# A change to a kernel

A Trainium2 kernel in Tile. Each change is traced through the code before it is run; then its result is given, and at the end why.

## The inputs

From the reference program:

~~~python
D_MODEL = 1024
BATCH = 1
SEQ = 1024
DEPTH = 1
NSA_HEADS = 8
NSA_KV_GROUPS = 2
NSA_HEAD_DIM = 64
CMP_BLOCK = 32
CMP_STRIDE = 16
CMP_HIDDEN = 128
SEL_BLOCK = 64
SEL_TOPK = 8
WINDOW = 512
Q_BLOCK = 128
GLA_HEADS = 4
GLA_DK = 64
GLA_DV = 128
GLA_CHUNK = 64
GLA_LOWRANK = 16
GLA_TAU = 16.0
D_FF = 2816
EPS = 1e-6
NEG_INF = -1e30
FORCE = 1e9
NSA_Q_W = NSA_HEADS * NSA_HEAD_DIM
NSA_KV_W = NSA_KV_GROUPS * NSA_HEAD_DIM
GLA_K_W = GLA_HEADS * GLA_DK
GLA_V_W = GLA_HEADS * GLA_DV
D_MIX = NSA_Q_W + GLA_V_W
IN_SPLITS = (NSA_Q_W, NSA_KV_W, NSA_KV_W, NSA_KV_W, NSA_KV_W, NSA_KV_W, NSA_KV_W, NSA_HEADS * 3, GLA_K_W, GLA_K_W, GLA_V_W, GLA_V_W, GLA_LOWRANK)
D_IN_PROJ = sum(IN_SPLITS)
kernel_name = 'nsa_gla_macaron_hybrid'
_drawn_inputs = setup_inputs
def setup_inputs(seed: int = 0) -> dict:
    key = jax.random.key(seed)
    ks = jax.random.split(key, 24)
    f32 = jnp.float32
    def nrm(k, shape, scale):
        return jax.random.normal(k, shape, f32) * scale
    def gain(k, n):
        return 1.0 + 0.02 * jax.random.normal(k, (DEPTH, n), f32)
    L = DEPTH
    return {
        'x': nrm(ks[0], (BATCH, SEQ, D_MODEL), 1.0),
        'ffn1_norm': gain(ks[1], D_MODEL),
        'ffn1_w_gate': nrm(ks[2], (L, D_MODEL, D_FF), D_MODEL ** -0.5),
        'ffn1_w_up': nrm(ks[3], (L, D_MODEL, D_FF), D_MODEL ** -0.5),
        'ffn1_w_down': nrm(ks[4], (L, D_FF, D_MODEL), D_FF ** -0.5),
        'mix_norm': gain(ks[5], D_MODEL),
        'w_in': nrm(ks[6], (L, D_MODEL, D_IN_PROJ), D_MODEL ** -0.5),
        'nsa_pe_k': nrm(ks[7], (L, CMP_BLOCK, NSA_HEAD_DIM), 0.02),
        'nsa_w1_k': nrm(ks[8], (L, CMP_BLOCK * NSA_HEAD_DIM, CMP_HIDDEN), (CMP_BLOCK * NSA_HEAD_DIM) ** -0.5),
        'nsa_w2_k': nrm(ks[9], (L, CMP_HIDDEN, NSA_HEAD_DIM), CMP_HIDDEN ** -0.5),
        'nsa_pe_v': nrm(ks[10], (L, CMP_BLOCK, NSA_HEAD_DIM), 0.02),
        'nsa_w1_v': nrm(ks[11], (L, CMP_BLOCK * NSA_HEAD_DIM, CMP_HIDDEN), (CMP_BLOCK * NSA_HEAD_DIM) ** -0.5),
        'nsa_w2_v': nrm(ks[12], (L, CMP_HIDDEN, NSA_HEAD_DIM), CMP_HIDDEN ** -0.5),
        'gla_w_a2': nrm(ks[13], (L, GLA_LOWRANK, GLA_K_W), GLA_LOWRANK ** -0.5),
        'gla_b_a': nrm(ks[14], (L, GLA_K_W), 0.1),
        'gla_norm': gain(ks[15], GLA_DV),
        'w_out': nrm(ks[16], (L, D_MIX, D_MODEL), D_MIX ** -0.5),
        'ffn2_norm': gain(ks[17], D_MODEL),
        'ffn2_w_gate': nrm(ks[18], (L, D_MODEL, D_FF), D_MODEL ** -0.5),
        'ffn2_w_up': nrm(ks[19], (L, D_MODEL, D_FF), D_MODEL ** -0.5),
        'ffn2_w_down': nrm(ks[20], (L, D_FF, D_MODEL), D_FF ** -0.5),
        'final_norm': 1.0 + 0.02 * jax.random.normal(ks[21], (D_MODEL,), f32),
    }
def setup_inputs(seed=0):
    import zlib
    import numpy as np
    out = dict(_drawn_inputs(seed))
    spreads = {}
    factors = {'ffn1_norm': 5.148,
     'mix_norm': 3.223,
     'nsa_pe_k': 200.0,
     'nsa_pe_v': 200.0,
     'gla_b_a': 3.404,
     'gla_norm': 21.069,
     'ffn2_norm': 29.276,
     'final_norm': 20.714}
    for name, (base, spread) in spreads.items():
        noise = np.random.default_rng([zlib.crc32(name.encode()), seed]).standard_normal(out[name].shape)
        drawn = base * np.exp(spread * noise) if base else spread * noise
        out[name] = __import__('jax').numpy.asarray(drawn.astype(out[name].dtype))
    for name, factor in factors.items():
        out[name] = (out[name] * factor).astype(out[name].dtype)
    return out
~~~

## The kernel

This version passes the check below. Parts that the changes do not touch are left out, as marked.

~~~python
from contextlib import ExitStack
import concourse.bass as bass
import concourse.tile as tile
from concourse import mybir
F32 = mybir.dt.float32
R32 = mybir.dt.float32r
BF = mybir.dt.bfloat16
I32 = mybir.dt.int32
AF = mybir.ActivationFunctionType
OP = mybir.AluOpType
AX = mybir.AxisListType
PSUM = bass.MemoryType.PSUM
D = 1024
T = 1024
KT = 8
FT = 22
EPS = 1e-6
NEG = -1e30
EARLY = (4, 5, 6, 7, 0, 1, 2, 3)
SLOT = (0, 1, 0, 1, 2, 3, 0, 1)
ORDER = [(b, g) for b in range(8) for g in range(2)]
SCR = (3, 0)
LAST = ((0, 512), (512, 768), (768, 1024))
HF = (1, 0)
EQ = ((0, 0), (0, 1), (1, 0), (2, 0), (1, 1))
PRE, APART, DELAY, QUAD, LA, LB, LC, LD, SD, SE, AHEAD, QM, PA, PB, Y1, Y2, TB, CD, CE, CF, YY, WF, NY = 2, 8, 8, 2, 1, 2, 2, 3, 0, 2, 3, 0, 6, 6, 4, 1, 3, 0, 0, 0, 8, 5, 0
# ... lines 27 to 32 stand in the diff
        self.ctx, self.tc, self.nc = ctx, tc, tc.nc
        self.ins, self.out, self.dbg = ins, out, dbg
        nc = self.nc
        pool = lambda name, bufs=1, **kw: ctx.enter_context(tc.tile_pool(name=name, bufs=bufs, **kw))
        self.const = pool("const")
        self.ident = self.const.tile([128, 128], F32, name="ident")
        self.ones = self.const.tile([128, 1], F32, name="ones")
        self.gains = self.const.tile([128, 4, KT], F32, name="gains")
# ... lines 41 to 44 left out
        self.ps = pool("ps", 1, space=PSUM)
# ... lines 46 to 50 left out
        self.side, self.owed, self.turn = [], 0, False
        ctx.enter_context(tc.manual_schedule())
    def tick(self, n=1):
        for _ in range(n):
            self.settle()
            if self.owed and (self.turn or not self.side):
# ... lines 57 to 59 left out
            elif self.side:
                self.turn = True
                try:
                    next(self.side[0])
                except StopIteration:
                    self.side.pop(0)
    def drain(self):
        while self.side:
# ... lines 68 to 74 left out
        if any(w is self.wtile[i] for w, _ in self.wrest):
# ... lines 76 to 87 left out
    def open_slots(self, n, kind, side="left"):
        stack = ExitStack()
        new = []
        for i in range(n):
            pool = stack.enter_context(self.tc.tile_pool(name=f"{kind}{len(self.stacks)}_{i}", bufs=1, side=side))
# ... lines 93 to 95 left out
    def close_slots(self):
        stack, old = self.stacks.pop()
        for s in old:
            self.vacant.remove(s)
        stack.close()
    def room(self, kinds):
        return sum(s[1] in kinds for s in self.vacant)
    def take(self, kinds, name, dt=R32, shape=(128, 2, 512)):
# ... lines 104 to 110 left out
        raise ValueError(f"no slot for {name}")
    def free(self, *tiles):
        for t in tiles:
            self.vacant.append(self.home.pop(id(t))[1])
# ... lines 115 to 124 left out
    def unring(self):
        for j, e in enumerate(self.ring):
            self.vacant += e or []
            self.ring[j] = None
    def open_banks(self, pairs):
        if self.pp:
            self.pp[0].close()
        stack = ExitStack()
        self.pp = stack, stack.enter_context(self.tc.tile_pool(name="pp" + "12"[pairs], bufs=1, space=PSUM))
    def pair(self):
        return self.pp[1].tile([128, 2, 512], F32, name="pair", tag="s", bufs=2)
    def one_bank(self, i):
        return (self.ps if i < 4 else self.pp[1]).tile([128, 512], F32, name="bank", tag=f"b{i}")
    def bank(self):
        self.nbank += 1
        return self.one_bank(self.nbank % 3)
    def split(self, hi, lo, src):
        self.nc.scalar.activation(hi, src, AF.Copy)
        self.nc.vector.tensor_tensor(lo, src, hi.bitcast(F32), OP.subtract)
    def mm3(self, ps, w, x, first, last):
        mm = self.nc.tensor.matmul
        mm(ps, w[0], x[0], start=first, stop=False, skip_group_check=True)
        mm(ps, w[0], x[1], start=False, stop=False, skip_group_check=True)
        mm(ps, w[1], x[0], start=False, stop=last, skip_group_check=True)
# ... lines 149 to 177 left out
    def squares(self, st, x, ts, k, eng, first="acc"):
# ... lines 179 to 182 left out
        elif n == 1 and first == "acc":
            sq = self.nt.tile([128, 512], F32, name="acc", bufs=1)
        else:
            sq = self.nt.tile([128, 512], F32, name=first if n == 1 else "sq")
# ... lines 187 to 193 left out
    def total(self, st, eng):
        acc, last = st["sums"]
        eng.tensor_tensor(acc, acc, last, OP.add)
        st["sums"] = [acc]
    def rms(self, st, bank=3):
# ... lines 199 to 201 left out
        ss = (self.one_bank(bank) if isinstance(bank, int) else bank[0])[:, :nt]
        for i, sq in enumerate(sums):
            for tt in range(nt):
                nc.tensor.matmul(ss[:, tt:tt + 1], sq[:, tt * 128:tt * 128 + 128], self.ones, start=(i == 0 and tt == 0),
                                 stop=(i == len(sums) - 1 and tt == nt - 1), skip_group_check=True)
# ... lines 207 to 213 left out
        st["rb"] = (self.one_bank(bank) if isinstance(bank, int) else bank[1])[:, :nt * 128]
# ... lines 215 to 218 left out
    def norm(self, st, x, h, which, half, bank=3, inplace=False, wait=0, pace=1):
# ... lines 220 to 222 left out
        for _ in range(1 + wait):
# ... lines 224 to 249 left out
    def combine(self, x, B, std, pace=1):
        nc = self.nc
        lo, hi = slice(0, 512), slice(512, T)
# ... lines 253 to 267 left out
        for name, k0, ts in (("T2", 4, hi), ("T3", 0, hi), ("T1", 0, lo), ("T4", 4, lo)):
# ... lines 269 to 287 left out
    def ffn(self, w, B, rb, std, late, load, raws, hooks):
        nc = self.nc
        S, V, G, W, X, Y, Z, Q, L = [], {}, [], {}, {}, {}, {}, {}, {}
        todo, seq, sets = [], [], [(2 - 2 * std) % 3]
        HK = FT // 2
# ... lines 293 to 334 left out
        def product(f, q, b, bank, first, last, post=None, keep=False):
            def mm():
# ... lines 337 to 341 left out
                for k in range(4):
                    ks = slice(k * 128, k * 128 + 128)
# ... lines 344 to 378 left out
        def plain(f, half):
# ... lines 380 to 397 left out
            def bank(m):
                if (f, half) not in Q:
                    Q[f, half] = banks2()
                if half and m and f not in L:
                    L[f] = self.take("TA", "l", F32)
                    send(L[f][:, 0], bd[1][f])
                return Q[f, half][m]
# ... lines 405 to 411 left out
        def strassen(f):
            def pair():
                if f not in X:
                    X[f], Y[f] = [self.one_bank((f - FT) % 2 * 2 + i) for i in range(2)]
                    partner(f)
                return X[f]
# ... lines 418 to 533 left out
        def second(q, k):
            one = q in (1, 6, 5, 3)
            half, og = {1: (0, 0), 2: (0, 0), 6: (0, 1), 7: (1, 1), 5: (1, 1), 4: (0, 1), 3: (1, 0)}[q]
            ts = slice(half * 512, half * 512 + 512)
            def mm(js, ks, cs=slice(0, 512)):
                if one not in banks:
                    banks[one] = [self.one_bank(i) for i in ((0, 1, 6, 7) if one else (2, 3, 4, 5))]
                for j in js:
                    for k in ks:
                        a, b, o = a2[q, k], b2[q, k], slice(j * 128, j * 128 + 128)
                        self.mm3(banks[one][j][:, cs], (a[:, 0, o], a[:, 1, o]), (b[:, 0, cs], b[:, 1, cs]),
                                 q in (1, 2, 7) and k == 0, k == HK - 1)
                        self.tick()
            def done(ks):
                for k in ks:
                    self.free(a2.pop((q, k)), b2.pop((q, k)))
            def store(j, cs=slice(0, 512)):
                ot, tc = og * 4 + j, slice(ts.start + cs.start, ts.start + cs.stop)
                nc.vector.scalar_tensor_tensor(x_[0][:, ot, tc], banks[one][j][:, cs], 0.25, x_[0][:, ot, tc],
                                               op0=OP.mult, op1=OP.add)
                if q in (2, 3, 4, 5):
                    hooks["post"](tc, ot)
# ... lines 556 to 561 left out
            last = range(HK - 4, HK)
            if q != 3 or k < last[0]:
                seq.append((("2", q, k), make, whole, (lambda: [store(j) for j in range(4)]) if k == HK - 1 else None))
                return
            seq.append((("2", q, k), make, lambda: None, None))
            if k == HK - 1:
                for cs in hooks.get("parts", (slice(0, 512),)):
                    for j in range(4):
                        seq.append((("3", j), None, lambda j=j, cs=cs: mm((j,), last, cs),
                                    lambda j=j, cs=cs: store(j, cs)))
                seq.append((("3", 4), None, lambda: done(last), None))
# ... lines 573 to 629 left out
        def go():
            for i, (key, _, mm, post) in enumerate(seq):
# ... lines 632 to 642 left out
                if key[0] == FT - 1 and key[1] in gone:
                    self.free(*B.pop(gone[key[1]]))
# ... lines 645 to 655 left out
    def fm(self, i, cols, h, half, often=2):
        p, w = self.bank(), self.weight(i)
        for k in range(KT):
            ks = slice(k % 4 * 128, k % 4 * 128 + cols)
            wk, hk = w[k // 4], h[half][k]
            self.mm3(p[:cols], (wk[:, 0, ks], wk[:, 1, ks]), (hk[:, 0], hk[:, 1]), k == 0, k == KT - 1)
# ... lines 662 to 664 left out
    def tm(self, p, ws, n, h, i, ks=range(KT), first=True, last=True):
        half, ts = i // 4, slice(i % 4 * 128, i % 4 * 128 + 128)
        per = 1024 // n
        mm = self.nc.tensor.matmul
        for k in ks:
            c = k % per * n
            w = self.weight(ws + k // per)[c // 512]
            c = slice(c % 512, c % 512 + n)
            a, b = h[half][k][:, 0, ts], h[half][k][:, 1, ts]
            f, l = first and k == 0, last and k == KT - 1
            mm(p, a, w[:, 0, c], start=f, stop=False, skip_group_check=True)
            mm(p, a, w[:, 1, c], start=False, stop=False, skip_group_check=True)
            mm(p, b, w[:, 0, c], start=False, stop=l, skip_group_check=True)
            if k % 2:
                self.tick()
    def gates_and_decays(self, gsT, gT, gates, la, wa, w3):
        nc = self.nc
        nc.scalar.activation(w3, wa, AF.Copy)
        nc.vector.tensor_tensor(w3[64:], wa[64:], w3[64:].bitcast(F32), OP.subtract)
        pg = self.pair()[:, 0, :256].rearrange("p (i c) -> p i c", i=8)
        for i in range(8):
            nc.tensor.transpose(pg[:, i], gT[:, i * 128:i * 128 + 128], self.ident[:32, :32])
        nc.scalar.activation(gates, pg, AF.Tanh, scale=0.5)
        nc.vector.tensor_scalar(gates, gates, 0.5, 0.5, op0=OP.mult, op1=OP.add)
        yield
        zs = []
        for j in range(4):
            if j % 2 == 0:
                pair = self.pair()
            z = pair[:, j % 2].rearrange("p (i c) -> p i c", i=2)
            for i in range(2):
                c = (2 * j + i) * 128
                nc.tensor.matmul(z[:, i], gsT[:96, c:c + 128], w3, start=(i == 0), stop=(i == 1),
                                 skip_group_check=True)
            nc.scalar.activation(la[:, 2 * j:2 * j + 2], z, AF.Abs)
            zs.append(z)
            yield
        nc.scalar.activation(la, la, AF.Exp, scale=-1.0)
# ... lines 703 to 708 stand in the diff
        yield
    def gla(self, h, qk, la, gv, wr, og_dram, one, work):
        nc, tc, ins = self.nc, self.tc, self.ins
        cg = one.tile([128, 256], F32, name="cg")
        nc.gpsimd.dma_start(cg, ins["c_gla"])
        gn = one.tile([128, 128], F32, name="gn")
        nc.gpsimd.dma_start(gn, ins["gla_norm"].to_broadcast([128, 128]))
        triu, amask = cg[:, :128], cg[:, 128:].bitcast(I32)
        S = [one.tile([128, 2, 256], F32, name=f"S{i}") for i in range(2)]
# ... lines 718 to 722 left out
        def decay(i):
            ts = slice(i * 128, i * 128 + 128)
            st = D[i] = {"p": self.pair()}
            b = st["p"][:, :, :128].rearrange("p c (a t) -> p c a t", a=2)
            for pr in range(2):
                for c, cs in enumerate(rows):
                    nc.tensor.matmul(b[:, c, pr], la[cs, i, pr * 128:pr * 128 + 128], triu[cs, cs],
                                     start=(pr == 0), stop=(pr == 1), skip_group_check=True)
            return b.rearrange("p c a t -> p a c t")
        def decay2(i, b):
            ts = slice(i * 128, i * 128 + 128)
            eb = work.tile([128, 2, 128], F32, name="eb", bufs=3)
            split = lambda t: t.rearrange("p a (c t) -> p a c t", c=2)
            nc.scalar.activation(split(eb), b, AF.Exp)
            ki = work.tile([128, 2, 128], F32, name="ki")
            nc.scalar.activation(split(ki), b, AF.Exp, scale=-1.0)
            bl = work.tile([128, 2, 2, 1], F32, name="bl")
            nc.vector.tensor_copy(bl, b[:, :, :, 63:64])
            es = work.tile([128, 2, 2, 64], F32, name="es")
# ... lines 742 to 750 left out
        def scores(i, p):
            A = p[:, :, 256:].rearrange("p j (r t) -> p j r t", r=2)
            for pr in range(2):
                for j, s in enumerate(rows):
# ... lines 755 to 759 left out
        def scores2(i, A, kp):
            am = A_sb[i % 2]
            nc.vector.copy_predicated(am, amask[:, None, None, :].to_broadcast([128, 2, 2, 128]), A)
            kt = work.tile([128, 2, 128], F32, name="kt")
            nc.scalar.activation(kt, kp, AF.Copy)
            D[i].update(am=am, kt=kt)
        def update(kt, v):
            kv = self.pair().rearrange("p c (a v) -> p c a v", a=2)
            for pr in range(2):
                for c, cs in enumerate(rows):
                    nc.tensor.matmul(kv[:, c, pr], kt[cs, pr], v[cs, pr * 256:pr * 256 + 256],
                                     start=True, stop=True)
            return kv
        def inter(i, c, o, eb, kv):
            cs = slice(c * 64, c * 64 + 64)
            if i or c:
                for pr in range(2):
                    for j, s in enumerate(rows):
                        nc.tensor.matmul(o[j][cs, pr], qz[i % 2][s, pr, cs], S[c][s, pr, j * 128:j * 128 + 128],
                                         start=False, stop=(c == 1 and pr == 1), skip_group_check=True)
# ... lines 780 to 784 left out
        def finish(i, o, sg):
            og = self.nt.tile([128, 512], F32, name="acc", bufs=1).rearrange("p (h t) -> p h t", h=4)
            for j in range(2):
                nc.scalar.activation(og.rearrange("p (r j) t -> p j r t", j=2)[:, j], o[j], AF.Square)
            ss = work.tile([128, 4], F32, name="ss")
            nc.vector.tensor_reduce(ss, og, AX.X, OP.add)
            nc.vector.tensor_scalar(ss, ss, 4.0 / 128, 4.0 * EPS, op0=OP.mult, op1=OP.add)
            nc.gpsimd.tensor_tensor(ss, ss, self.mhalf, OP.pow)
            og = self.nt.tile([128, 512], F32, name="sq").rearrange("p (h t) -> p h t", h=4)
            for hd in range(4):
                nc.vector.scalar_tensor_tensor(og[:, hd], o[hd % 2][:, hd // 2], ss[:, hd:hd + 1], sg[:, hd],
                                               op0=OP.mult, op1=OP.mult)
            return og
        def out(i, og, parts):
            n = 4 // len(parts)
            ot = work.tile([128, 2, 512], R32, name="ot", bufs=1)
            for hd in range(4):
                nc.tensor.transpose(parts[hd // n][:, hd % n], og[:, hd], self.ident)
            for k, pT in enumerate(parts):
# ... lines 804 to 806 left out
            for s in range(2):
                nc.sync.dma_start(og_dram[half][:, s, 4:8, ts],
                                  ot[:, s].bitcast(F32).rearrange("p (h t) -> p h t", h=4))
        def lead():
# ... lines 811 to 817 left out
            p = self.pair()
# ... lines 819 to 821 left out
        D, og = {}, None
        self.side.append(lead())
        yield
        for i in range(8):
            pr = self.one_bank(i % 2 * 2)
            cut = 4 if i < 7 else 6
            self.tm(pr, wr, 512, h, i, range(0, cut))
# ... lines 829 to 832 left out
            elif i < 7:
                p = self.pair()
# ... lines 835 to 844 left out
            for hd in range(4):
                nc.tensor.matmul(o[hd % 2][:, hd // 2], am[:, hd % 2, hd // 2], gv[:, i, hd * 128:hd * 128 + 128],
                                 start=(hd < 2), stop=False, skip_group_check=True)
            inter(i, 0, o, eb, kv)
            self.tm(pr, wr, 512, h, i, range(cut, 8))
            sg = work.tile([128, 4, 128], F32, name="sg", bufs=1)
# ... lines 851 to 857 left out
            if og is not None:
                out(i - 1, og, [t[:, 2:] for t in o4])
            og = finish(i, o, sg)
        self.later(4)
        yield
        out(7, og, [self.one_bank(3).rearrange("p (h t) -> p h t", h=4)])
    def compress(self, X, Kc, Vc, one):
# ... lines 865 to 867 left out
        W = []
# ... lines 869 to 881 left out
        for b, (w1, w2, pe) in enumerate(W):
# ... lines 883 to 888 left out
            for j in range(16):
                nc.tensor.matmul(pz, w1[:, j], X[b][:, :, j % 8, j // 8:j // 8 + 63], start=(j == 0), stop=False,
                                 skip_group_check=True)
                if j % 8 == 7:
                    yield
            nc.tensor.matmul(p[:, 128:129], pb, self.ones, start=False, stop=True, skip_group_check=True)
# ... lines 895 to 924 left out
    def queries(self, w, q0, h, Qfd, Q1d, K2, masks, st, early, start):
        nc, tc, ins = self.nc, self.tc, self.ins
        cm, idb, cs = masks
        nc.gpsimd.dma_start(cm, ins["c_mask"])
        nc.gpsimd.dma_start(idb, ins["c_ident"])
        nc.sync.dma_start(cs, ins["c_sel"])
        for b in range(2):
            for g in range(2):
                nc.gpsimd.dma_start(K2[b, g][64:], ins["c_kx"][b])
# ... lines 934 to 947 left out
    def keys(self, w, h, K1, K2, V):
        nc = self.nc
        for b in range(2):
            for half in range(2):
                ts = slice(half * 512, half * 512 + 512)
                p = self.fm(w + 4 + b, 128, h, half, 1)
                for g in range(2):
                    pg = p[g * 64:g * 64 + 64]
                    nc.scalar.activation(K1[b, g][:64, ts], pg, AF.Copy)
                    hi = K1[b, g][:64, ts].bitcast(F32)
# ... lines 958 to 971 stand in the diff
        many = lambda t: t[:, :, None].to_broadcast([128, 8, 64])
        word = lambda i, n: small[:, i:i + n]
        p = scr[:, :512].rearrange("p (h n) -> p h n", h=8)
        nm, den, gc = word(0, 8), word(8, 8), word(16, 8)
        s = bank().rearrange("p (h n) -> p h n", h=8)
        nc.tensor.matmul(s, self.ident_r, Q[:, 1].bitcast(R32), start=True, stop=False,
                         skip_group_check=True)
        for r in range(4):
            nc.tensor.matmul(s[:, 2 * r:2 * r + 2], Q[:, 0, r * 128:r * 128 + 128], self.Kc, start=False, stop=(r == 3),
                             skip_group_check=True)
            if r % 2:
                yield
        nc.gpsimd.tensor_copy(gc.rearrange("p (r g) -> p r g", g=2),
                              self.gates[:, b, :24].rearrange("p (g r c) -> p r g c", g=2, r=4)[:, :, :, 0])
# ... lines 986 to 995 left out
        if b == 0:
            nc.vector.tensor_scalar(den, den, cs[:, 128:129], None, op0=OP.mult)
# ... lines 998 to 1003 left out
        if b >= 4:
# ... lines 1005 to 1012 left out
            keep = cs[:, 0:64].rearrange("p (b s) -> p b s", b=4)
            add = cs[:, 64:128].rearrange("p (b s) -> p b s", b=4)
# ... lines 1015 to 1022 left out
        pT = bank()
# ... lines 1024 to 1026 left out
        if b >= 4:
            tri = cm[:, 256:512].rearrange("p (j i) -> p j i", i=16)[:, None].to_broadcast([128, 2, 16, 16])
# ... lines 1029 to 1042 left out
        pt = out()
# ... lines 1044 to 1049 left out
        if b >= 4:
            for _ in range(Y1):
                yield
            sT = bank()[:32, :128]
            nc.tensor.transpose(sT, sel, self.ident)
            yield
            sv = scr[:32, 512:640]
            nc.scalar.activation(sv.bitcast(R32), sT, AF.Copy)
            nc.scalar.dma_start(seld[b - 4].rearrange("s g t -> (s g) t"), sv)
# ... lines 1059 to 1065 stand in the diff
        while chains or live:
            wait -= 1
# ... lines 1068 to 1115 stand in the diff
                    p = pp.tile([128, 640], F32, name="p", tag="p1")
                p = p[:, :nr * n].rearrange("p (r n) -> p r n", r=nr)
                den = sp.tile([128, 4], F32, name="den1", bufs=4)
                nm = sp.tile([128, 4], F32, name="nm1", bufs=4)
                def top():
                    if nr == 1:
                        nc.vector.tensor_reduce(nm[:, :1], sv, AX.XY, OP.max, negate=True)
                    else:
                        nc.vector.tensor_reduce(nm[:, :nr], sv, AX.X, OP.max, negate=True)
                def exp():
                    for i in range(nr):
                        nc.scalar.activation(p[:, i].rearrange("p (c w) -> p c w", c=nch), sv[:, i * nch:i * nch + nch],
                                             AF.Exp, bias=nm[:, i:i + 1], accum_out=den[:, i:i + 1])
                def scale():
                    rd = sp.tile([128, 4], F32, name="rd", bufs=4)
                    nc.vector.reciprocal(rd[:, :nr], den[:, :nr])
                    for i, r in enumerate(rs):
                        hd = g * 4 + r
                        gt = gates[:, b, hd * 3 + 1 + br:hd * 3 + 2 + br]
                        eng = nc.vector if b < SD or b < SE and i == 0 else nc.gpsimd
                        eng.tensor_scalar(p[:, i], p[:, i], rd[:, i:i + 1], gt, op0=OP.mult, op1=OP.mult)
                return dict(p=[p[:, i] for i in range(nr)], lo=lo, nk=n // 128, top=top, exp=exp, scale=scale)
            mm = nc.tensor.matmul
            late, slot, stored = [], [0], [0]
            def flush(keep=0):
                while len(late) > keep:
                    if keep and late[0][0] and ends and ends[-1][1] == slot[0]:
                        return
                    late.pop(0)[1]()
            def tiles(b, br, g, P, st):
                lo, nk = P[0]["lo"], P[0]["nk"]
                heads = [p for u in P for p in u["p"]]
                def step(k):
# ... lines 1149 to 1154 left out
                    pt = tp.tile([128, 2, 512], R32, name="pt", tag="pt")
# ... lines 1156 to 1161 left out
                    def product():
                        if br and k == 0:
                            st["o", g] = self.one_bank(2)
                            mm(st["o", g], Vc[:, g], st["pc"][:, g], start=True, stop=False, skip_group_check=True)
                        o, v = st["o", g], V[:, lo + k, 2 * br + g]
                        last = not br and k == nk - 1
                        mm(o, v, pt[:, 0], start=False, stop=False, skip_group_check=True)
                        mm(o, v, pt[:, 1], start=False, stop=last, skip_group_check=True)
                        if last:
                            ends.append((collect(b, g, o), slot[0]))
                            next(ends[-1][0])
                    late.append((br and k == 0, product))
                    yield
                return [step(k) for k in range(nk)]
            def collect(b, g, o):
# ... lines 1177 to 1182 left out
                lo = self.nt.tile([128, 512], F32, name="hf")[:64]
                nc.scalar.activation(lo, f[64:], AF.Copy)
                yield
                nc.gpsimd.tensor_tensor(lo, f[:64], lo, OP.add)
                yield
                hi = self.nt.tile([128, 512], F32, name="hf")[:64]
                if b < CE:
                    nc.vector.tensor_copy(hi.bitcast(R32), lo)
                else:
                    nc.scalar.activation(hi.bitcast(R32), lo, AF.Copy)
                yield
                nc.gpsimd.tensor_tensor(lo.bitcast(R32), lo, hi, OP.subtract)
                half, ts = b // 4, slice(b % 4 * 128, b % 4 * 128 + 128)
                eng = nc.gpsimd if (b, g) == ORDER[-1] else nc.sync
                for s, t in enumerate((hi, lo)):
                    eng.dma_start(og_dram[half][g * 64:g * 64 + 64, s, 0:4, ts],
                                  t.rearrange("p (r t) -> p r t", r=4))
                stored[0] += half == 0
            ends, res = [], {}
            units = [(b, g, br, rs) for b, g in ORDER for br in (1, 0)
                     for rs in (((0, 1, 2, 3),) if b < QUAD else ((0, 1), (2, 3)) if b < 4 else ((0,), (1,), (2,), (3,)))]
            def step_ends():
                for _ in range(2 * len(ends) - 1):
                    if ends and next(ends[0][0], ends) is ends:
                        ends.pop(0)
            def first_half():
                if stored[0] == 8:
                    stored[0] = 0
                    for k in range(KT):
                        nc.sync.dma_start(h0[k].bitcast(F32), og_dram[0][:, :, k])
            def scores(n):
                if n >= len(units):
                    return None
                b, g, br, rs = units[n]
                if rs[0] == 0 and br:
                    i = ORDER.index((b, g)) + AHEAD
                    if i < 16:
                        Q[ORDER[i]] = queries(*ORDER[i])
                if rs[0] == 0 and br and b not in res:
                    pc = tp.tile([128, 2, 512], R32, name="pct", tag="pct", bufs=3)
                    for i in range(4):
                        nc.sync.dma_start(pc[i % 2 * 64:i % 2 * 64 + 64, i // 2].bitcast(F32),
                                          pcd[b, i // 2 * 64:i // 2 * 64 + 64, i % 2])
                    res[b] = {"pc": pc}
                return soft(b, br, rs, g, Q[b, g])
            work, done, prev, P = [], [], None, {}
            nxt = scores(0)
            for n, (b, g, br, rs) in enumerate(units):
                cur, slot[0] = nxt, n
                for d in done:
                    d[0] += 1
                if done and done[0][0] > (LA if b < QUAD else LB if b < 4 else LC if b == 4 else LD):
                    work += done.pop(0)[1]
                    quota, owed = max(len(work) * len(rs) / 4, QM), 0.5
                take = []
                if work:
                    owed += quota
                    take = [work.pop(0) for _ in range(min(int(owed), len(work)))]
                    owed -= len(take)
                cur["top"]()
                if prev:
                    prev["scale"]()
# ... lines 1245 to 1250 stand in the diff
                flush(2)
                for t in take[2:]:
                    for _ in range(3):
                        next(t)
                flush(2)
                prev = cur
                step_ends()
                P.setdefault((b, g, br), []).append(cur)
                if rs[-1] == 3:
                    done.append([0, tiles(b, br, g, P[b, g, br], res[b])])
                if (b, g, br, rs[0]) == (*ORDER[-2], 1, 0):
                    self.weights(self.wproj)
                    self.owed = 0
                    self.raws(0)
                if n == len(units) - WF:
                    self.fetch()
                elif n > len(units) - WF:
                    self.settle()
                first_half()
# ... lines 1270 to 1280 stand in the diff
    def mixer(self, x, h, w, free_x, new_x):
        nc, tc, ins = self.nc, self.tc, self.ins
        xs = self.xs
        Qfd = self.dram.tile([8, 128, 4, 128], F32, name="Qfd")
        Q1d = self.dram.tile([8, 2, 128, 4, 128], F32, name="Q1d")
        og = [self.dram.tile([128, 2, KT, 512], F32, name=f"og{i}") for i in range(2)]
        c0 = ExitStack()
        with ExitStack() as c2:
            gp = c2.enter_context(tc.tile_pool(name="gp", bufs=1))
            la = gp.tile([128, 8, 256], F32, name="la")
            qk = gp.tile([128, 4, T], F32, name="qk")
            with ExitStack() as c1:
                one = c1.enter_context(tc.tile_pool(name="one", bufs=1))
                gsT = one.tile([96, T], R32, name="gsT")
                gT = one.tile([32, T], F32, name="gT")
                unit = one.tile([64, 1], F32, name="unit")
                nc.gpsimd.dma_start(unit, ins["c_unit"])
                X = [one.tile([128, 2, 8, 64], F32, name=f"X{b}") for b in range(2)]
                def ev(i, half, p):
                    ts = slice(half * 512, half * 512 + 512)
                    if i == 0:
                        for o in (0, 64):
                            nc.scalar.activation(gsT[o:o + 32, ts], p[:32], AF.Identity, bias=unit[:32])
                        nc.scalar.activation(gT[:, ts], p[32:64], AF.Copy)
                        nc.vector.scalar_tensor_tensor(gsT[32:64, ts], p[:32], unit[:32], gsT[:32, ts].bitcast(F32),
# ... lines 1306 to 1323 left out
                mc = c0.enter_context(tc.tile_pool(name="mc", bufs=1, side="right"))
                gates = self.gates = mc.tile([128, 8, 32], F32, name="gates")
                Kc = self.Kc = mc.tile([128, 2, 64], F32, name="Kc")
                Vc = self.Vc = mc.tile([128, 2, 128], R32, name="Vc")
                cp = c1.enter_context(tc.tile_pool(name="cp", bufs=2))
                wa = cp.tile([96, 256], F32, name="wa", bufs=1)
                for o in (0, 32, 64):
                    nc.gpsimd.dma_start(wa[o:o + 32], ins["w_a2"])
                w3 = cp.tile([96, 256], R32, name="w3", bufs=1)
# ... lines 1333 to 1339 stand in the diff
                        self.later(1)
                self.drain()
            gq = c2.enter_context(tc.tile_pool(name="gq", bufs=1))
            work = c2.enter_context(tc.tile_pool(name="work", bufs=2))
            gv = gq.tile([128, 8, 512], F32, name="gv")
            gla = self.gla(h, qk, la, gv, w + 11, og, gq, work)
            next(gla)
            for i in range(8):
                p = self.one_bank(i % 2)
                self.tm(p, w + 7, 512, h, i)
# ... lines 1350 to 1359 left out
        with ExitStack() as c3:
            kp = c3.enter_context(tc.tile_pool(name="kp", bufs=1, side="right"))
            K1 = {(b, g): kp.tile([128, T], R32, name=f"K1{b}{g}") for b in range(2) for g in range(2)}
            K2 = {(b, g): kp.tile([128, T], R32, name=f"K2{b}{g}") for b in range(2) for g in range(2)}
            vp = c3.enter_context(tc.tile_pool(name="vp", bufs=1, side="right"))
            V = vp.tile([128, 8, 4, 128], R32, name="V")
            cm = vp.tile([128, 512], BF, name="cm")
            idb = vp.tile([128, 128], BF, name="idb")
            cs = vp.tile([128, 4 * 32 + 1], F32, name="cs")
            masks = cm, idb, cs
            self.ident_r = vp.tile([128, 128], R32, name="ident_r")
            nc.gpsimd.dma_start(self.ident_r, ins["c_ident"])
            qp = c3.enter_context(tc.tile_pool(name="qp", bufs=4, side="right"))
# ... lines 1373 to 1376 left out
            def queries(b, g):
# ... lines 1378 to 1389 left out
            pcd = self.dram.tile([8, 128, 2, 512], F32, name="pcd")
            seld = self.dram.tile([4, 16, 2, 128], F32, name="seld")
            Qf, Q, room, there, due = {}, {}, [], [], []
# ... lines 1393 to 1395 left out
                    nc.sync.dma_start(Qf[n][:, 0], Qfd[EARLY[n]].rearrange("p r t -> p (r t)"))
                    nc.sync.dma_start(Qf[n][:, 1], self.bias[EARLY[n]].bitcast(F32))
                else:
                    due.append(n)
            def start(half):
                there.append(half)
# ... lines 1402 to 1408 stand in the diff
            def chain(n, slot):
                b = EARLY[n]
                while n not in Qf or slot > 1 and HF[1] not in there:
                    yield
                if not room:
                    words = self.nt.tile([128, 512], F32, name="acc", bufs=1)
                    pairs = [self.pair() for _ in range(2)]
                    room.extend([words, [pairs[0][:, 0], pairs[1][:, 0], self.one_bank(3), pairs[0][:, 1]], {}])
                if slot not in room[2]:
                    room[2][slot] = self.ring[SCR[slot // 2]][slot % 2][0].tile([128, 1024], F32, name="scr", tag="s")
                words, banks, scr = room
                c = self.compressed(
                    b, Qf[n], masks, scr[slot], words[:, slot * 128:slot * 128 + 128], lambda: banks[slot],
                    lambda: self.raw.tile([128, 1024], F32, name="raw", tag="raw").bitcast(R32)
                    .rearrange("p (s n) -> p s n", s=2), pcd, seld)
                for e in c:
                    if e and n + PRE < len(EARLY):
                        load(n + PRE)
                    elif e and n + 1 == len(EARLY):
                        Q.update({c: queries(*c) for c in ORDER[:AHEAD]})
                    yield
# ... lines 1430 to 1437 stand in the diff
            self.ringkind = "T"
# ... lines 1439 to 1445 stand in the diff
        h.append([self.take("A", "h") for _ in range(KT)])
        x = new_x()
        load = lambda half: [nc.sync.dma_start(x[:, k:k + 2, half * 512:half * 512 + 512],
                                               xs[:, k:k + 2, half * 512:half * 512 + 512])
                             for k in range(0, KT, 2)]
        load(0)
        self.fetch(1)
        while ends:
            step_ends()
            self.fetch(1)
        self.fetch(6 - self.wnext)
        for k in range(KT):
            nc.sync.dma_start(h[1][k].bitcast(F32), og[1][:, :, k])
# ... lines 1459 to 1463 left out
    def run(self, ffn=True):
        nc, tc, ins = self.nc, self.tc, self.ins
        st = [None]
        def new_x():
            st[0] = ExitStack()
            p = st[0].enter_context(tc.tile_pool(name="xp", bufs=1, side="right"))
            return p.tile([128, KT, T], F32, name="x")
        def free_x():
            st[0].close()
        self.wproj = [ins["w_out"][i % KT] for i in range(KT + 2)]
# ... lines 1474 to 1477 left out
        h = [[self.take("AT", "h") for _ in range(KT)] for _ in range(2)]
        raws = {}
        def one(w, f, m, cut=None):
            t = self.take("RTA", "up", F32, (128, 1024)) if m else self.raw.tile([128, 1024], F32, name="raw", tag="raw")
            raws.setdefault(f, [None, None])[m] = t
            for cs in cut or (slice(0, 1024),):
                nc.sync.dma_start(t[:, cs], w[f, m][:, cs])
                if cut and cs.start == 0:
# ... lines 1486 to 1507 left out
        for k in range(0, KT, 2):
# ... lines 1509 to 1514 left out
        def begin(step, settle):
            for k in range(KT):
# ... lines 1517 to 1520 left out
        def first(std):
# ... lines 1522 to 1526 left out
            rms = [self.rms(n, 6 + i) for i, n in enumerate(ns)]
            rb = rms_of[0] = self.take("TA", "rb", F32)
            for half, t0 in enumerate((0, 24)):
# ... lines 1530 to 1533 left out
                for k in range(KT):
# ... lines 1535 to 1551 left out
            for k in range(KT):
# ... lines 1553 to 1558 left out
            for k in range(KT + 2):
                if k > 1:
                    lows.pop(0)()
                if k < KT:
# ... lines 1563 to 1571 left out
        self.xs = self.dram.tile([128, KT, T], F32, name="xs")
        hm, xb, acc = [None, None], [None], [None]
        def post(ts, ot):
# ... lines 1575 to 1580 left out
            if ot % 4 == 3:
                ks = slice(ot - 3, ot + 1)
                nc.sync.dma_start(self.xs[:, ks, ts], xx[:, ks, ts])
                self.total(ns2[half], nc.vector)
            if ot == (3 if half else 7):
                self.drain()
                self.side.append(mixed(half))
        def mixed(half):
            hm[half] = [self.take("A", "h") for _ in range(KT)]
# ... lines 1590 to 1592 left out
        def again(src):
            def load(half, og):
                ks, ts = slice(og * 4, og * 4 + 4), slice(half * 512, half * 512 + 512)
                nc.sync.dma_start(xb[0][:, ks, ts], src[:, ks, ts])
# ... lines 1597 to 1603 left out
        step, settle, go = self.ffn(w1, B, lambda: rms_of[0][:, 0], std, 5, loader(w1), raws,
                                    {"post": post, "x": again(ins["xT"]), (10, "A22"): self.round_consts,
                                     ("2", 3, 2): lambda: self.raws(0), ("3", 0): lambda: self.later(2),
                                     (std, "A11"): lambda: self.free(*B.pop("12"), rms_of[0])})
        begin(step, settle)
        self.side.append(first(std))
# ... lines 1610 to 1617 left out
        xs = self.dram.tile([128, KT, T], F32, name="xs2")
# ... lines 1619 to 1631 left out
        def finish(st, ts, bank, wait):
            x = xb[0]
            for _ in range(wait):
# ... lines 1635 to 1659 left out
        for half in range(2):
            ts = slice(half * 512, half * 512 + 512)
            for i in range(2 * half, KT + 2 * half):
# ... lines 1663 to 1668 left out
                if ot % 2:
                    ks = slice(ot - 1, ot + 1)
# ... lines 1671 to 1705 left out
    at = dict(q=0, kc=512, vc=640, ks=768, vs=896, kw=1024, vw=1152, gn=1280, gq=1304, gk=1560, gv=1816,
              gr=2328, ga=2840)
# ... lines 1708 to 1712 left out
    tiles = [feat(np.concatenate([col("ga", 0, 16), zero(16), col("gn", 0, 24), zero(72)], 1))]
# ... lines 1714 to 1717 left out
    tiles += [feat(col(n)) for n in ("ks", "kw")]
# ... lines 1719 to 1740 left out
    same = (i[:, None] <= i[None]) & (i[:, None] // 64 == i[None] // 64)
# ... lines 1742 to 1788 left out
~~~

## The check

Each version is built for the chip and then run in the instruction-level simulator with its race detector on. The run must end, and the outputs must be finite and agree with the reference within bounds. A version can fail by a data race, a semaphore race, a deadlock, NaN or inf, wrong values, a read of memory that it has not written, or a refusal by the build. The simulator fills memory that was never written with NaN and refuses most reads of bytes that still belong to an earlier tile. Tile gives a tile its slot at its first write; tiles of one tag take their slots in the order in which the code first writes them, while other ready work may be reordered; a deadlock over slots is found when the kernel is built.

## Change 1, to the kernel above

~~~diff
--- before.py
+++ after.py
@@ -27,6 +27,7 @@
 PLAN = {0: "l", 1: "l", 2: "l", 3: "l", 4: "l", 5: "l", 6: "l", 7: "l", 14: "0s", 15: "s", 16: "0s", 17: "s", 18: "s",
         19: "0s", 20: "0s", 21: "s", 22: "x", 30: "1", 31: "1", 32: "1", 33: "1", 34: "y"}
 LOOK = 4
+CLOSE = 6
 AHEAD2 = 12
 class Layer:
     def __init__(self, ctx, tc, ins, out, dbg):
@@ -703,6 +704,7 @@
         yield
         nc.scalar.activation(la, la, AF.Ln, bias=1.0)
         yield
+        yield
         for j, z in enumerate(zs):
             lj = la[:, 2 * j:2 * j + 2]
             nc.vector.scalar_tensor_tensor(lj, z, 0.0, lj, op0=OP.min, op1=OP.subtract)
@@ -958,14 +960,20 @@
                     nc.scalar.activation(K1[b, g][64:, ts], hi, AF.Copy)
                     nc.vector.tensor_tensor(K2[b, g][:64, ts], pg, hi, OP.subtract)
             self.later(1)
-        for j in range(4):
-            p = self.bank().rearrange("p (i v d) -> p i v d", i=2, v=4)
-            for i in range(2):
-                self.tm(p[:, i], w + 6, 256, h, 2 * j + i, first=(i == 0), last=(i == 1))
+        def multiply(p, j, i):
+            self.tm(p[:, i], w + 6, 256, h, 2 * j + i, first=(i == 0), last=(i == 1))
+        def store(p, j):
             for i in range(2):
                 nc.scalar.activation(V[:, 2 * j + i, :, :64], p[:, i], AF.Copy)
                 nc.vector.tensor_tensor(V[:, 2 * j + i, :, 64:], p[:, i],
                                         V[:, 2 * j + i, :, :64].bitcast(F32), OP.subtract)
+        for j in range(4):
+            p = self.bank().rearrange("p (i v d) -> p i v d", i=2, v=4)
+            multiply(p, j, 0)
+            if j < 3:
+                multiply(p, j, 1)
+                store(p, j)
+        return lambda: multiply(p, 3, 1), lambda: store(p, 3)
     def compressed(self, b, Q, masks, scr, small, bank, out, pcd, seld):
         nc = self.nc
         cm, idb, cs = masks
@@ -1059,7 +1067,7 @@
         yield
         yield
         nc.gpsimd.dma_start(pcd[b], pt.bitcast(F32))
-    def braid(self, chains, apart, delay):
+    def braid(self, chains, apart, delay, close=0):
         chains, live, wait = list(chains), {}, 0
         for _ in range(delay):
             yield
@@ -1068,48 +1076,51 @@
             if chains and wait <= 0 and chains[0][0] not in live:
                 slot, c = chains.pop(0)
                 live[slot] = c
-                wait = apart
+                wait = apart if len(chains) > 4 else close
             for slot in list(live):
                 try:
                     next(live[slot])
                 except StopIteration:
                     del live[slot]
             yield
-    def attention(self, queries, Q, pcd, K1, K2, V, og_dram, h0, masks):
+    def products(self, b, br, rs, g, Q, K1, K2, masks):
+        nc = self.nc
+        idb, md, mw = masks[1], masks[0][:, :128], masks[0][:, 128:256]
+        lo = max(0, b - 4) if br else 0
+        n = (b + 1 - lo) * 128
+        nr = len(rs)
+        nch = 2 if n > 512 else 1
+        w = n // nch
+        s = self.pair()
+        if nr == 4:
+            s = s.rearrange("p c (i w) -> p (c i) w", i=2)
+        per = 2 if nr == 4 else 1
+        for i, r in enumerate(rs):
+            for c in range(nch):
+                k0 = lo * 128 + c * w
+                for j, kk in enumerate((K1, K2)):
+                    nc.tensor.matmul(s[:, i + c, :w], Q[:, j, r], kk[br, g][:, k0:k0 + w],
+                                     start=(j == 0 and i % per == 0), stop=False, skip_group_check=True)
+            spots = [(n - 128, md)]
+            if br and b >= 4:
+                spots.append((0, mw))
+            for m0, m in spots:
+                c = i + m0 // w
+                o0 = m0 % w
+                nc.tensor.matmul(s[:, c, o0:o0 + 128], idb, m, start=False, stop=(i % per == per - 1),
+                                 skip_group_check=True)
+        return lo, n, nch, s[:, :nr * nch, :w]
+    def attention(self, queries, Q, pcd, K1, K2, V, og_dram, h0, masks, first, store):
         nc, tc, ins, gates, Vc = self.nc, self.tc, self.ins, self.gates, self.Vc
         with ExitStack() as ctx:
             pp = ctx.enter_context(tc.tile_pool(name="pp", bufs=PB))
             tp = ctx.enter_context(tc.tile_pool(name="tp", bufs=5))
             one = ctx.enter_context(tc.tile_pool(name="one", bufs=1))
             sp = ctx.enter_context(tc.tile_pool(name="sp", bufs=2))
-            cm, idb, cs = masks
-            md, mw = cm[:, :128], cm[:, 128:256]
             cnt = [0, 0]
             def soft(b, br, rs, g, Q):
-                lo = max(0, b - 4) if br else 0
-                n = (b + 1 - lo) * 128
+                lo, n, nch, sv = first.pop(0) if first else self.products(b, br, rs, g, Q, K1, K2, masks)
                 nr = len(rs)
-                nch = 2 if n > 512 else 1
-                w = n // nch
-                s = self.pair()
-                if nr == 4:
-                    s = s.rearrange("p c (i w) -> p (c i) w", i=2)
-                per = 2 if nr == 4 else 1
-                for i, r in enumerate(rs):
-                    for c in range(nch):
-                        k0 = lo * 128 + c * w
-                        for j, kk in enumerate((K1, K2)):
-                            nc.tensor.matmul(s[:, i + c, :w], Q[:, j, r], kk[br, g][:, k0:k0 + w],
-                                             start=(j == 0 and i % per == 0), stop=False, skip_group_check=True)
-                    masks = [(n - 128, md)]
-                    if br and b >= 4:
-                        masks.append((0, mw))
-                    for m0, m in masks:
-                        c = i + m0 // w
-                        o0 = m0 % w
-                        nc.tensor.matmul(s[:, c, o0:o0 + 128], idb, m, start=False, stop=(i % per == per - 1),
-                                         skip_group_check=True)
-                sv = s[:, :nr * nch, :w]
                 if nr * n > 640 or not br:
                     p = pp.tile([128, 1024], F32, name="p", tag="p0", bufs=PA)
                 else:
@@ -1245,6 +1256,8 @@
                 for t in 2 * take[:2]:
                     next(t)
                 cur["exp"]()
+                if n == 1:
+                    store()
                 for t in take[:2]:
                     next(t)
                 nxt = scores(n + 1)
@@ -1270,11 +1283,12 @@
             prev["scale"]()
             for _, d in done:
                 work += d
-            for t in work:
+            for i, t in enumerate(work):
                 for _ in t:
                     pass
                 flush(2)
-                step_ends()
+                if len(work) - i < 5:
+                    step_ends()
                 first_half()
             flush()
         return step_ends, ends
@@ -1333,7 +1347,7 @@
                 comp = self.compress(X, Kc, Vc, cp)
                 next(comp)
                 next(comp)
-                self.side.append(self.braid([(0, self.gates_and_decays(gsT, gT, gates, la, wa, w3)), (1, comp)], 4, 0))
+                self.side.append(self.braid([(0, self.gates_and_decays(gsT, gT, gates, la, wa, w3)), (1, comp)], 4, 0, 4))
                 for i, half in ((3, 1), (4, 1), (5, 1), (6, 0), (6, 1)):
                     ev(i, half, self.fm(w + i, 128, h, half))
                     if half:
@@ -1402,7 +1416,7 @@
                 if half == HF[0]:
                     for n in range(PRE):
                         load(n)
-                    self.side.append(self.braid([(SLOT[n], chain(n, SLOT[n])) for n in range(8)], APART, DELAY))
+                    self.side.append(self.braid([(SLOT[n], chain(n, SLOT[n])) for n in range(8)], APART, DELAY, CLOSE))
                 else:
                     while due:
                         load(due.pop(0))
@@ -1430,8 +1444,10 @@
             self.away.update({w + 21: 4, w + 22: 5})
             with tc.tile_pool(name="st", bufs=1, side="right") as st:
                 self.queries(w + 15, q0, h, Qfd, Q1d, K2, masks, st, lambda: qtile(R32), start)
-            self.keys(w + 15, h, K1, K2, V)
+            multiply, store = self.keys(w + 15, h, K1, K2, V)
             self.drain()
+            first = [self.products(0, br, range(4), 0, Q[0, 0], K1, K2, masks) for br in (1, 0)]
+            multiply()
             self.free(*h[0], *h[1])
             self.unring()
             self.close_slots()
@@ -1439,7 +1455,7 @@
             self.open_slots(10, "T")
             self.pairs(0)
             h = [[self.take("T", "h") for _ in range(KT)]]
-            step_ends, ends = self.attention(queries, Q, pcd, K1, K2, V, og, h[0], masks)
+            step_ends, ends = self.attention(queries, Q, pcd, K1, K2, V, og, h[0], masks, first, store)
         c0.close()
         self.ringkind = "A"
         self.open_slots(28, "A")
~~~

### Trace

1. The diff in order.
- Constant `CLOSE = 6`.
- `gates_and_decays`: one more `yield` before the reads of `zs` (PSUM pair tiles).
- `keys`: for j = 3 the second `tm` and the store to V are returned as lambdas. The bank tile `p` (b0 to b2) lives longer.
- `braid`: spacing becomes `close` once four or fewer chains remain.
- `products`: split out of `soft`. Writes a `pair` tile (tag "s", bufs=2).
- `attention`: two precomputed score tiles in `first`, and `store()` at n == 1.
- Tail loop: `step_ends()` runs only when `len(work) - i < 5`. Touches `ends`, `late` and the `pt` tag of pool `tp` (bufs=5).
- `mixer`: braid arguments 4, 0, 4 and APART, DELAY, CLOSE; `first` is computed before `multiply()`.

2. `gates_and_decays`. Does the later read of `zs` block anything? There are two chains. After the first pop `len(chains)` is 1, so `wait = close` = 4, the old spacing. Gates now read z on trip 9 instead of 8, while compress starts on trip 5. Where compress allocates `p` is left out, so whether it contends for the pair slots cannot be shown from the printed lines. Nothing printed leads to a failure.

3. `braid` for the eight chains. Pops 0 to 2 leave 7, 6, 5 and wait 8; pops 3 onward leave 4 or fewer and wait 6. Could two chains then share scratch or a bank? `chains[0][0] not in live` still keeps one chain per slot. Slots 0 to 3 use `pairs[0][:, 0]`, `pairs[1][:, 0]`, b3 and `pairs[0][:, 1]`, four distinct 2 KiB banks. `load(n + PRE)` and `while n not in Qf` still gate the Q tiles. The raw pool's buffer count is not printed. Distinct slots close the bank question.

4. `keys` and `multiply`. For j = 3, i = 0 starts the bank (`start` at k == 0) and i = 1 comes later with no start, on the other 256 columns. Could a `first_mm` clear those bits in between? By the Trainium skill's PSUM page, `first_mm` clears only the bank it writes. Between the two come `drain` (chains on the pair banks and b3) and `products` (pair banks), none in b0 to b2. `multiply()` precedes `self.free(*h[0], *h[1])` and `unring()`, so its operands are live.

5. `products` before attention. Units 0 and 1 are (0, 0, 1, (0,1,2,3)) and (0, 0, 0, (0,1,2,3)); `first` is built for br 1 then 0, g = 0, `range(4)`, so they match. With b = 0: lo = 0, n = 128, nch = 1, w = 128, result `s[:, :4, :128]`, with heads 0, 1 in one bank and 2, 3 in the other; starts at i = 0 and 2. Q[0, 0] is put in by the last chain, which `drain` completes. Both pair slots are filled; the third pair, at `scores(2)`, follows the exp of unit 0, the reader of the first. No `open_banks` stands between. Legal and ordered.

6. `store()` at n == 1. Who reads V[:, 6:8] first? The first tiles enter `work` when `done[0][0] > LA`, that is age 2, at n = 2. The store is emitted at n = 1, and no new b-bank tile is written before it, since `late` is empty. Closed.

7. Tail loop. There are 4 + 4 + 8 + 8 + 16*4 = 88 units, so the last n is 87. Tiles of (7,0,0), eight of them, were appended at n = 79 and reach age 4 > LD = 3 at n = 83. With quota 2 and owed 0.5, two go at each of n = 83 to 86. After `flush(2)` at 86, `late` holds k6 and k7 of (7,0,0).

8. At n = 87 (7,1,1), appended at 83, is released: lo = 3, nk = 5, quota 1.25, owed 1.75, one taken. Its k = 0 product, F, has flag `br and k == 0` true. `late` = [k6, k7, F]; `flush(2)` pops k6. Remaining: 4 tiles of (7,1,1), then 8 of (7,1,0), so `len(work)` = 12 in the tail.

9. Tail i = 0: `late` = [k7, F, k1]; k7 is popped. It is `last`, so `ends.append((collect(b, g, o), slot[0]))` records slot 87. Now 12 - 0 < 5 is false, so the collect is not advanced. i = 1: `late` = [F, k1, k2]; `flush(2)` meets `keep and late[0][0] and ends and ends[-1][1] == slot[0]`: 2, true, non-empty, 87 == 87, so it returns. `slot[0]` never changes in the tail.

10. When does the hold end? Only when `ends` empties. The first `step_ends()` is at i = 8, one `next` per trip with one entry (2*1 - 1 = 1). Printed collect stages after the opening are the copy to lo, the add, the hi copy, and the final subtract with DMA. At best four nexts, i = 8 to 11, and each comes after that trip's flush. So nothing is popped from i = 1 through i = 11; the final `flush()` emits F.

11. Is holding 13 products harmful? Each holds a `pt` from `tp`, bufs=5, with no override on tag "pt". F and k1 to k4 take all five by i = 3. The sixth `pt`, at i = 4, can be written only when F's matmul has read the first, and F comes later in TensorE order than the transposes of i = 4 to 11.

12. Does TensorE reach F regardless? The transposes of those eight tiles land in PSUM, and each bank is released only after the copy into its `pt`, stuck since i = 4. The step's bank choice is left out, but likely it has fewer than eight banks for the eight tiles. The transposes must stop by i = 11 at the latest. TensorE then waits for a copy, the copy waits for a `pt` release, and that release waits for F behind the transposes on TensorE. `tc.manual_schedule()` keeps TensorE's instructions in the order written, so F cannot pass. It is a cycle.

13. Did the old tail escape? It advanced the collect at i = 0 to 3, emptied `ends`, and flushed at i = 4, with at most one `pt` write waiting on an F emitted in the same trip. That agrees with a passing kernel.

14. Weighing. The head hunks close on the printed lines, apart from the unprinted allocations in steps 2 and 3. The tail follows from unit counts and bufs=5, on every schedule under `manual_schedule`. The forecast is a deadlock over the `pt` slots, found at build.

Verdict before the run: it deadlocks (chance of passing: 5 in 100).

### Result

The version deadlocked.

~~~text
DeadlockException: Deadlock detected!
Tile pt_11164 (needed by I-11165, InstActivation from kernel.py::1170) is waiting for a slot of tag 'pt' (without tag= or offset=, a tile's tag is its name) of pool 'tp' (bufs=5); all of that tag's slots are held by pt_11114, pt_11128, pt_11140, pt_11148, pt_11156.
Tile bank_11183 (needed by I-11184, InstMatmult from kernel.py::1163) is waiting for a slot of tag 'b3' of pool 'ps' (bufs=1); all of that tag's slots are held by bank_11159.
If the tiles on a line above must be live at the same time, raise bufs= for their tag or give some of them another tag.
  line 1800, in kernel: with tile.TileContext(nc) as tc:
~~~

## Trying a fix

Steps 9 to 12 found this fault. The five holders of tag 'pt' in pool 'tp' (bufs=5) and waiting pt_11164 are its queue; bank_11183 waits behind bank_11159 on b3. A repair can advance the collect from the first tail trips, so the guard on `step_ends()` goes.

~~~diff
--- before.py
+++ after.py
@@ -1284,10 +1284,9 @@
             for _, d in done:
                 work += d
-            for i, t in enumerate(work):
+            for t in work:
                 for _ in t:
                     pass
                 flush(2)
-                if len(work) - i < 5:
-                    step_ends()
+                step_ends()
                 first_half()
             flush()
~~~

The collect opened at the first tail trip is advanced on each trip, so `ends` empties after about four, and `flush(2)` then emits the held product in time for the sixth 'pt' tile. Later trips find `ends` empty, so a guard there would save nothing. The other hunks stay. Scheduling had already passed them when it stopped, but a race or wrong value in the delayed `multiply`, `store` or early `products` could still have been hidden. Chance of passing: 87 in 100.

The patched version passed the check.

The pass confirms that advancing the collect on every tail trip ends the deadlock, with the other hunks in place, though none of them was tested alone and the patched version was not run on a chip. The patch cures the fault. It gives up one part of the change, the delayed `step_ends()`. The printed lines show no other place with this slip. The count of "about four" trips rests partly on the left-out opening of `collect`.

## Why change 1 failed

The rule is in `flush`: when `keep` is not 0, a flagged product at the head of `late` stays while the last entry of `ends` has a number equal to `slot[0]`, and each product behind it keeps a `pt` out of `bufs=5`. In the tail loop `slot[0]` stands still, so until the final `flush()` only emptying `ends` lifts the hold. Before the change the unconditional `step_ends()` did that within a few trips.

On a chip. The build stops while the instructions are being ordered, so no program exists and nothing reaches a chip.

The trace in hindsight. Steps 9 to 12 decided it, and the message bears out the cycle. Step 12 rested on left-out lines for the bank choice.

Step 10 is not settled by the printed lines in "nothing is popped from i = 1 through i = 11". The printed tail of `collect` has three `yield` lines, and its opening is left out, so the exact end is open. At least three nexts are needed, at i = 8 to 10, so the hold lasts through i = 10 and F is emitted no earlier than the flush of i = 11, still behind the transposes of that trip.

Step 6 says more than the printed lines show in "no new b-bank tile is written before it, since `late` is empty": `late` is indeed empty at n = 1, but it holds only products, and does not govern the early queries or left-out bank uses. The patched version keeps that store and passed, which settles the doubt for this check.

To carry over. When a loop's call that empties a list is made conditional, check every test that holds work back while that list is non-empty, and count the slots the held work keeps against `bufs`.
